# A change to a kernel

A Trainium2 kernel in raw Bass. Each change is traced through the code before it is run; then its result is given, and at the end why.

## The inputs

From the reference program:

~~~python
D_MODEL = 1024
BATCH = 1
SEQ = 256
DEPTH = 2
HEAD_DIM = 64
Q_BLOCK = 128
GLA_HEADS = 4
GLA_DK = 64
GLA_DV = 128
GLA_GATE_RANK = 16
GLA_GATE_TAU = 16.0
GLA_CHUNK = 64
DSA_HEADS = 8
IDX_HEADS = 8
IDX_DIM = 64
DSA_TOPK_MAX = 256
FOX_HEADS = 8
FORGET_BIAS_MEAN = 2.0
DIL_HEADS = 8
DIL_PATTERNS = ((128, 1), (512, 4), (2048, 16))
REL_BUCKETS = 32
REL_MAX_DIST = 2048
REL_HEADS = 8
D_FF = 2816
N_EXPERTS = 8
TOP_K = 2
D_FF_EXPERT = 3584
ALPHA = (2 * DEPTH) ** 0.25
BETA = (8 * DEPTH) ** -0.25
LN_EPS = 1e-5
AB_SPLITS = (GLA_HEADS * GLA_DK, GLA_HEADS * GLA_DK, GLA_HEADS * GLA_DV, GLA_HEADS * GLA_DV, GLA_GATE_RANK,
             DSA_HEADS * HEAD_DIM, DSA_HEADS * HEAD_DIM, DSA_HEADS * HEAD_DIM,
             IDX_HEADS * IDX_DIM, IDX_DIM, IDX_HEADS)
CD_SPLITS = (FOX_HEADS * HEAD_DIM, FOX_HEADS * HEAD_DIM, FOX_HEADS * HEAD_DIM, FOX_HEADS,
             DIL_HEADS * HEAD_DIM, DIL_HEADS * HEAD_DIM, DIL_HEADS * HEAD_DIM)
W_AB = sum(AB_SPLITS)
def setup_inputs(seed=0):
    out = dict(first_inputs(seed))
    for name, value in second_inputs(seed + 1).items():
        if name != "x":
            out[name + "_2"] = value
    return out
def setup_inputs(seed=0):
    import zlib
    import numpy as np
    out = dict(_drawn_inputs(seed))
    spreads = {}
    factors = {'b_gate_a': 4.054,
     'g_norm_a': 8.0,
     'b_forget': 33.664,
     'mix_norm_g_2': 5.167,
     'conv_b_2': 9.813,
     'conv_ln_g_2': 18.81,
     'conv_ln_b_2': 19.562,
     'ffn_norm_g_2': 3.972,
     'final_norm_g_2': 7.738}
    for name, (base, spread) in spreads.items():
        noise = np.random.default_rng([zlib.crc32(name.encode()), seed]).standard_normal(out[name].shape)
        drawn = base * np.exp(spread * noise) if base else spread * noise
        out[name] = jnp.asarray(drawn.astype(out[name].dtype))
    for name, factor in factors.items():
        out[name] = (out[name] * factor).astype(out[name].dtype)
    return out
~~~

## The kernel

This version passes the check below. Parts that the changes do not touch are left out, as marked.

~~~python
import concourse.bass as bass
from concourse import mybir
from contextlib import ExitStack
F32 = mybir.dt.float32
F32R = mybir.dt.float32r
I32 = mybir.dt.int32
U32 = mybir.dt.uint32
ALU = mybir.AluOpType
ACT = mybir.ActivationFunctionType
AX = mybir.AxisListType
P = 128
T = 256
TT = T // P
D = 1024
KT = D // P
# ... lines 16 to 88 left out
def build(nc, x_in, ln_g, ln_b, rel_table, w_in_ab, w_gate_a, b_gate_a, g_norm_a, w_out_ab, w_in_cd,
# ... lines 90 to 93 left out
    ctx = ExitStack()
    with ctx:
        def sb(name, shape, dt=F32):
            return ctx.enter_context(nc.sbuf_tensor(name, shape, dt))
        def sem(name):
            return ctx.enter_context(nc.semaphore(name))
        ring = sb("ring", [P, UNITS, UW])
        x = sb("x", [P, TT, D])
# ... lines 102 to 109 stand in the diff
        y_at = nc.sbuf_base
        y = sb("y", [P, TT, D])
        ysplit = nc.alloc_sbuf_tensor_at("ysplit", [P, 2, D], F32R, offset=y_at)
        ident = sb("ident", [P, P])
        ident_r = sb("ident_r", [P, P], F32R)
        cum = sb("cum", [P, TT, T])
        causal = sb("causal", [P, T])
        iota = sb("iota", [P, P])
# ... lines 118 to 123 left out
        third_low_at = nc.sbuf_base
        tq = sb("tq", [P, 4, T])
        nr = sb("nr", [P, TT, 512])
        wl3 = nc.alloc_sbuf_tensor_at("wl3", [P, UW], F32R, offset=third_low_at)
        tk = sb("tk", [P, 4, T])
        nv_at = nc.sbuf_base
        nv = sb("nv", [P, TT, 512])
        nv_r = nc.alloc_sbuf_tensor_at("nv_r", [P, TT, 512], F32R, offset=nv_at)
# ... lines 132 to 139 left out
        score_at = nc.sbuf_base
        score = sb("score", [P, TT, T])
        keymask = nc.alloc_sbuf_tensor_at("keymask", [P, TT, T], F32R, offset=score_at)
        lg = sb("lg", [P, 2, 512])
        third_at = nc.sbuf_base
        pr = sb("pr", [P, 2, 512])
        pT = sb("pT", [P, 2, 512])
        wh3 = nc.alloc_sbuf_tensor_at("wh3", [P, UW], F32R, offset=third_at)
# ... lines 148 to 160 left out
        bank = [psum[:, i, :] for i in range(8)]
# ... lines 162 to 171 left out
        wnraw = yf[:, 0:KT * NARROW]
        def early(w):
            return w[:, 0:KT * 152].rearrange("p (k n) -> p k n", k=KT)
        def later(w):
            return w[:, KT * 152:KT * NARROW].rearrange("p (k n) -> p k n", k=KT)
# ... lines 177 to 184 left out
        hs = tk[:, 0:2, :]
        hn = tk[:, 2:4, :]
# ... lines 187 to 274 left out
        m_one = sem("expert_first_product")
        m_two = sem("expert_second_product")
        m_silu = sem("expert_silu")
        m_gate = sem("expert_gated")
        m_tr = sem("expert_hidden_transposed")
        m_high = sem("expert_hidden_upper")
        m_low = sem("expert_hidden_lower")
        unit_used = sem("expert_unit_used")
# ... lines 283 to 288 stand in the diff
        h_low = [sem("gated_lower_0"), sem("gated_lower_1")]
        down_done = [sem("down_done_0"), sem("down_done_1")]
        route_ready = sem("routes_ready")
        trip_ready = sem("trip_ready")
        cur_ready = sem("expert_columns_ready")
        disp_ready = sem("dispatch_ready")
        xe_done = sem("gathered")
        xe_ready = sem("gathered_copied")
# ... lines 297 to 322 left out
        def as_cols(i):
            return ring[:, i, :].rearrange("p (k n) -> p k n", k=KT)
        def as_wide(i):
            return ring[:, i, :].rearrange("p (k n) -> p k n", k=KT // 2)
# ... lines 327 to 347 left out
        def _(sp):
# ... lines 349 to 427 left out
        def _(pe):
# ... lines 429 to 434 left out
            def first_of(ins):
                if freed:
                    ins.then_inc(freed.pop(), 1)
            def split_unit(form):
# ... lines 439 to 441 left out
                if form == "cols":
                    return (w_h.rearrange("p (k n) -> p k n", k=KT), w_l.rearrange("p (k n) -> p k n", k=KT))
# ... lines 444 to 446 left out
            def thirds(o, ws, xs, first, final, turned=False):
                a, b_ = (ws, xs) if not turned else (xs, ws)
                last = pe.matmul(o, a[0], b_[0], start=first, stop=False)
                first_of(last)
                pe.matmul(o, a[0], b_[1], start=False, stop=False)
                return pe.matmul(o, a[1], b_[0], start=False, stop=final)
# ... lines 453 to 458 left out
            def proj_transposed(middle=None):
                ps = step_bank()
                h_, l_ = split_unit("cols")
                for c in range(2):
# ... lines 463 to 465 left out
                    for k in range(KT):
                        need(k)
                        last = thirds(ps[:, c * T:(c + 1) * T], (h_[:, k, n], l_[:, k, n]), (xTh[:, k, :], xTl[:, k, :]),
                                      k == 0, k == KT - 1)
                last.then_inc(step_done, 1)
                split_done()
            def proj_natural(middle=None):
                ps = step_bank()
                h_, l_ = split_unit("cols")
                for t in range(TT):
# ... lines 476 to 478 left out
                    for k in range(KT):
                        last = thirds(ps[:, t * 256:(t + 1) * 256], (h_[:, k, :], l_[:, k, :]), (xTh[:, k, m], xTl[:, k, m]),
                                      k == 0, k == KT - 1, turned=True)
                last.then_inc(step_done, 1)
                split_done()
            def narrow(part, c0, n):
                ps = step_bank()
                for k in range(KT):
                    need(k)
                    last = thirds(ps[0:n, 0:T], (part(wnh)[:, k, c0:c0 + n], part(wnl)[:, k, c0:c0 + n]), (xTh[:, k, :], xTl[:, k, :]),
                                  k == 0, k == KT - 1)
                last.then_inc(step_done, 1)
                pe.wait_ge(step_evac, steps[0])
                ps = step_bank()
                for t in range(TT):
                    last = pe.transpose(ps[:, t * n:(t + 1) * n], nt[0:n, t * P:(t + 1) * P], ident[0:n, 0:n])
                last.then_inc(step_done, 1)
            def transposes(src, n=None, ks=range(KT)):
                for t in range(TT):
                    if n == 0:
                        pe.wait_ge(x_in_sem[t], 16)
                    for k in ks:
# ... lines 501 to 504 left out
                        first_of(last)
# ... lines 506 to 509 left out
            def need(k):
                if fresh and k % 2 == 0:
                    before, ks = fresh[0]
                    pe.wait_ge(tr_low, before + (k - ks[0]) // 2 + 1)
# ... lines 514 to 516 left out
            def group_scores(g, q, k, forget=False, masked=False):
# ... lines 518 to 522 left out
                for hh in range(2):
# ... lines 524 to 526 left out
                    first_of(last)
# ... lines 528 to 532 left out
            def group_turn(g, to, before):
                G, t, hp, n = step_of(g)
                pe.wait_ge(a_exp, g + 1)
                if before > 0:
                    pe.wait_ge(a_pT, before)
                for hh in range(2):
                    for s in range(t + 1):
                        last = pe.transpose(to[:, (2 * hh + s) * P:(2 * hh + s + 1) * P],
                                            pr[:, g % 2, hh * T + s * P:hh * T + (s + 1) * P], ident[:, :])
                        first_of(last)
                last.then_inc(a_tr, 1)
            def group_values(g, v, to, freed_by):
# ... lines 545 to 550 left out
                for hh in range(2):
                    h = 2 * hp + hh
                    o = t * 256 + (2 * (g % 2) + hh) * HD
                    for s in range(t + 1):
                        last = pe.matmul(to[:, o:o + HD], pT[:, g % 2, (2 * hh + s) * P:(2 * hh + s + 1) * P],
                                         v[:, s, h * HD:(h + 1) * HD], start=(s == 0), stop=(s == t))
                        first_of(last)
                last.then_inc(a_pv, 1)
            def trio_scores(g):
# ... lines 560 to 563 left out
                for pair in range(2 if r == 0 else 1):
                    hp = 2 * (G % 2) + (pair if r == 0 else r - 1)
                    for hh in range(2):
# ... lines 567 to 572 left out
                        first_of(last)
                last.then_inc(a_scores, 1)
            def trio_turn(g):
                pe.wait_ge(a_exp, g + 1)
                pe.wait_ge(a_pT, g)
                for c in range(4):
                    c_ = slice(c * P, (c + 1) * P)
                    last = pe.transpose(bank[2][:, c_], pr[:, g % 2, c_], ident[:, :])
                    first_of(last)
                last.then_inc(a_tr, 1)
            def trio_values(g):
# ... lines 584 to 588 left out
                for h in range(4) if r == 0 else range(2 * r - 2, 2 * r):
                    t = int(r > 0)
                    for s in range(t + 1):
# ... lines 592 to 595 left out
                        first_of(last)
                last.then_inc(a_pv, 1)
            def turn_out(j, to, groups, scored):
# ... lines 599 to 601 left out
                for kk in range(2):
                    for t in range(TT):
                        last = pe.transpose(to[:, kk * T + t * P:kk * T + (t + 1) * P],
                                            u[:, t, (2 * j + kk) * P:(2 * j + kk + 1) * P], ident[:, :])
                        first_of(last)
                last.then_inc(o_turned, 1)
            def out_unit(j, turned, middle=None):
                h_, l_ = split_unit("rows")
                pe.wait_ge(o_low, turned)
                for i, (kk, t, n) in enumerate([(kk, t, n) for kk in range(2) for t in range(TT) for n in range(2)] if j < 3 else
# ... lines 612 to 616 left out
                    xs = (uTh[:, k, m], uTl[:, k, m]) if k < 4 else (xTh[:, k, m], xTl[:, k, m])
                    c = slice(n * 512, (n + 1) * 512)
                    last = thirds(bank[4 + 2 * t + n][:, :], (h_[:, kk, c], l_[:, kk, c]), xs,
                                  k == 0, k == KT - 1, turned=True)
                    if k == KT - 1:
                        last.then_inc(sums_part if t + n < 2 else sums_done, 1)
                split_done()
                sums[0] += j == 3
            def up(s, ft, shift=0):
# ... lines 626 to 641 stand in the diff
                pe.wait_ge(h_low[s], 2 * c + 2 + shift)
                for f, t, n in ([(f, t, n) for t in range(TT) for n in range(2) for f in range(2)] if final else
                                [(f, t, n) for f in range(2) for t in range(TT) for n in range(2)]):
                    m = slice(t * P, (t + 1) * P)
                    n_ = slice(n * 512, (n + 1) * 512)
                    last = thirds(bank[4 + 2 * t + n][:, :], (h_[:, f, n_], l_[:, f, n_]),
                                  (hTh[:, c % 2, f, m], hTl[:, c % 2, f, m]),
                                  first and f == 0, final and f == 1, turned=True)
                    if final and f == 1 and t + n < 2:
# ... lines 651 to 674 left out
            for i, w in enumerate((0, 0, 1)):
                ps = step_bank()
                pe.matmul(ps[0:8, 0:REL], rel[:, w, :], onehot[:, i, :], start=True, stop=True).then_inc(step_done, 1)
# ... lines 678 to 680 left out
            for c0, n in ((0, 24), (24, P)):
                ps = step_bank()
                for k in range(KT):
                    last = thirds(ps[0:n, 0:T], (early(wnh)[:, k, c0:c0 + n], early(wnl)[:, k, c0:c0 + n]),
                                  (xTh[:, k, :], xTl[:, k, :]), k == 0, k == KT - 1)
                last.then_inc(step_done, 1)
            pe.wait_ge(step_evac, steps[0] - 1)
            ps = step_bank()
            for t in range(TT):
                last = pe.transpose(ps[:, t * 24:(t + 1) * 24], nt[0:24, t * P:(t + 1) * P], ident[0:24, 0:24])
            last.then_inc(step_done, 1)
            pe.wait_ge(consts_in, CONSTS)
            ps = step_bank()
            for t in range(TT):
                pe.matmul(ps[:, t * T:(t + 1) * T], nt[0:16, t * P:(t + 1) * P], wgate[:, :], start=True, stop=False)
                last = pe.matmul(ps[:, t * T:(t + 1) * T], ones[0:1, :], bgate[:, :], start=False, stop=True)
            last.then_inc(step_done, 1)
            def index_scores(i):
# ... lines 699 to 703 left out
                for hh in range(2):
                    rows = slice(HD * hh, HD * hh + HD)
                    last = pe.matmul(bank[hh][:, 0:n], ta[rows, hp, t * P:(t + 1) * P], kiT[rows, 0:n], start=True, stop=True)
                    first_of(last)
                last.then_inc(idx_scores, 1)
            def gate_sums():
                pe.wait_ge(ls_b, 1)
                ps = step_bank()
                for c in range(2):
                    for t in range(TT):
                        last = pe.matmul(ps[:, c * T:(c + 1) * T], gnat[:, t, c * P:(c + 1) * P], cum[:, t, :],
                                         start=(t == 0), stop=(t == 1))
                        first_of(last)
                last.then_inc(step_done, 1)
            def gla_products():
                pe.wait_ge(idx_relu, 8)
                pe.wait_ge(gla_ops, 1)
                for h in range(4):
# ... lines 722 to 732 left out
                    ):
                        last = pe.matmul(o, kk, qq, start=True, stop=True)
                        first_of(last)
                    last.then_inc(gla_A, 1)
            def gla_outputs():
                pe.wait_ge(gla_Am, 4)
                pe.wait_ge(step_evac, 14)
                for h in range(4):
                    v_ = slice(h * P, (h + 1) * P)
                    first_of(pe.matmul(bank[4][:, v_], gA[:, h, 0:P], nw[:, 0, v_], start=True, stop=True))
# ... lines 743 to 805 left out
            for w in range(12):
# ... lines 807 to 815 left out
                if w == 2:
                    pe.wait_ge(ls_b, 2)
                    ps = step_bank()
                    for t in range(TT):
                        last = pe.matmul(ps[0:8, 0:T], lf[:, t * 8:(t + 1) * 8], cum[:, t, :], start=(t == 0), stop=(t == 1))
                        if t == 0:
                            first_of(last)
# ... lines 823 to 835 left out
            ps = step_bank()
            pe.matmul(ps[:, 0:8], cum[:, 0, 0:P], chosen[:, 0:8], start=True, stop=True)
            pe.matmul(ps[:, 8:16], cum[:, 0, P:T], chosen[:, 0:8], start=True, stop=False)
            pe.matmul(ps[:, 8:16], cum[:, 1, P:T], chosen[:, 8:16], start=False, stop=True)
            pe.matmul(ps[0:1, 16:24], ones[:, 0:1], chosen[:, 0:8], start=True, stop=False)
            pe.matmul(ps[0:1, 16:24], ones[:, 0:1], chosen[:, 8:16], start=False, stop=True).then_inc(step_done, 1)
            def gather(n):
                pe.wait_ge(disp_ready, n)
                for k in range(KT):
                    for t in range(TT):
                        last = pe.matmul(bank[6 + k // 4][:, (k % 4) * P:(k % 4 + 1) * P], x[:, t, k * P:(k + 1) * P],
                                         disp[:, t, :], start=(t == 0), stop=(t == 1))
                        first_of(last)
# ... lines 849 to 861 left out
            def unit(form):
                u_, loads, i, n = halves.place()
                pe.wait_ge(taken[0][u_], loads)
                k = KT // 2 if form == "wide" else 2
                return (upper_half[i].rearrange("p (k n) -> p k n", k=k), lower_half[i].rearrange("p (k n) -> p k n", k=k))
            def expert_up(c, w, j, e):
                if c >= 1 and j == 0:
                    pe.wait_ge(m_gate if w else m_silu, e * NCH_M + c)
                h_, l_ = unit("wide")
                for kk in range(4):
                    k = 4 * j + kk
                    last = thirds(bank[w][:, :], (h_[:, kk, :], l_[:, kk, :]), (xTh[:, k, 0:P], xTl[:, k, 0:P]),
                                  k == 0, k == KT - 1, turned=True)
# ... lines 875 to 877 left out
            def expert_turn(c, e):
# ... lines 879 to 881 left out
                for f in range(4):
                    last = pe.transpose(bank[2 + c % 2][:, f * P:(f + 1) * P], mg[:, f * P:(f + 1) * P], ident[:, :])
                    if f == 0:
                        first_of(last)
                last.then_inc(m_tr, 1)
            def expert_down(c, e):
                for j in range(2):
                    h_, l_ = unit("rows")
                    if j == 0:
                        pe.wait_ge(m_low, e * NCH_M + (c + 1))
                    for kk in range(2):
                        f = 2 * j + kk
                        for n in range(2):
                            n_ = slice(n * 512, (n + 1) * 512)
                            last = thirds(bank[4 + n][:, :], (h_[:, kk, n_], l_[:, kk, n_]),
# ... lines 897 to 901 left out
            def scatter(n, t, b):
                pe.wait_ge(ye_ready, 2 * n)
                for h_ in range(2):
                    c = slice(h_ * 512, (h_ + 1) * 512)
                    first_of(pe.matmul(bank[b + h_][:, :], dispT[:, t * P:(t + 1) * P], ysplit[:, 0, c], start=True, stop=False))
# ... lines 907 to 936 left out
            first_of(pe.transpose(bank[0][:, 0:P], ident[:, :], ident[:, :]))
# ... lines 938 to 941 left out
            for i in range(4):
                if i == 0:
                    ps = step_bank()
                last = pe.transpose(ps[:, i * 32:(i + 1) * 32], convw[:, i * P:(i + 1) * P], ident[0:32, 0:32])
# ... lines 946 to 979 left out
            for t in range(TT):
                for c in range(4):
                    last = pe.transpose(bank[1 + t][:, c * P:(c + 1) * P], ta[:, c, t * P:(t + 1) * P], ident[:, :])
                    first_of(last)
# ... lines 984 to 995 left out
        def _(act):
# ... lines 997 to 1006 left out
            def upper(after=None, count=0):
                u_, loads, i, n = halves.place()
                s_ = halves.s
                act.wait_ge(landed[s_][u_], loads * 16)
                if after is not None:
                    act.wait_ge(after, count)
                elif not isinstance(n, int) or n >= 2:
                    act.wait_ge(split_used[s_], n - 1)
                act.activation(upper_half[i], ring[:, u_, :], ACT.Copy).then_inc(hi_ready[s_], 1)
            def copy_transposed(gs=range(4)):
                for g in gs:
                    trs[0] += 1
                    act.wait_ge(tr_done, trs[0])
                    act.activation(xTh[:, 2 * g:2 * g + 2, :], bank[g].rearrange("p (k t) -> p k t", k=2),
                                   ACT.Copy).then_inc(tr_evac, 1)
# ... lines 1022 to 1026 left out
            def copy_step(dst, func=ACT.Copy, scale=1.0):
                act.activation(dst, step_out().rearrange("p (k t) -> p k t", k=2), func,
                               scale=scale).then_inc(step_evac, 1)
            def log_sigmoid_parts(ps, z, a):
                link(act.activation(z, ps, ACT.Copy))
# ... lines 1032 to 1046 left out
            def group_copy(g, of):
# ... lines 1048 to 1053 left out
                act.activation(dst, src, ACT.Copy).then_inc(a_pT, 1)
# ... lines 1055 to 1062 left out
                                          bias=negmax[:, 4 * (g % 2) + h:4 * (g % 2) + h + 1], accum_out=rsum[:, col:col + 1])
                last.then_inc(a_exp, 1)
            def trio_copy(g):
                act.wait_ge(a_tr, g + 1)
                act.wait_ge(a_pv, g - 1)
                act.activation(pT[:, g % 2, :], bank[2][:, :], ACT.Copy).then_inc(a_pT, 1)
            def out_upper(j, of, turned):
                act.wait_ge(o_turned, turned)
# ... lines 1071 to 1084 stand in the diff
                    if c >= 2 and f == 0:
                        act.wait_ge(down_done[s], c - 1 + shift_half[0])
                    act.activation(hTh[:, c % 2, f, :], hn[:, f, :], ACT.Copy).then_inc(h_high[s], 1)
            shift_half = [0]
            def deviations(n, of, spare):
                for t in range(TT):
                    c = 4 * t
                    act.wait_ge(sums_ready, 2 * n + t + 1)
                    link(act.activation(stat[:, c + 3:c + 4], stat[:, c:c + 1], ACT.Identity, bias=stat[:, c + 1:c + 2]))
                    link(act.activation(stat[:, c + 2:c + 3], stat[:, c + 3:c + 4], ACT.Copy, scale=1.0 / D))
                    act.activation(spare[:, t, :], of[:, t, :], ACT.Square, bias=stat[:, c + 2:c + 3], scale=-1.0,
                                   accum_out=ms[:, t:t + 1]).then_inc(dev_ready, 1)
            def ffn(s):
# ... lines 1098 to 1108 left out
                if s == 0:
                    upper()
# ... lines 1111 to 1115 left out
            act.activation(ident_r[:, :], ident[:, :], ACT.Copy)
            copy_transposed()
            upper()
            for i in range(3):
                act.activation(relrow[:, i, :], step_out()[0:8, 0:REL], ACT.Copy).then_inc(step_evac, 1)
            upper()
            act.wait_ge(small_in, 96)
            act.activation(wnh[:, :], wnraw, ACT.Copy).then_inc(narrow_hi, 1)
# ... lines 1124 to 1131 left out
            upper()
            copy_step(ta[:, 2:4, :])
            upper()
            act.activation(nt[:, :], step_out()[0:24, 0:T], ACT.Copy).then_inc(step_evac, 1)
            act.activation(kiT[:, :], step_out()[:, 0:T], ACT.Copy).then_inc(step_evac, 1)
            act.activation(wi[:, :, :], step_out()[:, 0:48].rearrange("p (t n) -> p t n", t=2)[:, :, 16:24], ACT.Copy)\
# ... lines 1138 to 1181 left out
            for w in range(2, AB_UNITS):
# ... lines 1183 to 1197 left out
                else:
                    copy_step(nr[:, :, half_], ACT.Silu)
                upper()
# ... lines 1201 to 1204 left out
            for j in range(2):
                ab_gap(24 + 2 * j)
                upper()
                ab_gap(25 + 2 * j)
            ab_gap(28)
            upper()
            deviations(0, y, u)
            upper(sums_done, 1)
# ... lines 1213 to 1215 left out
            upper(down_done[0], NCH_D)
# ... lines 1217 to 1227 left out
            for w in range(12):
# ... lines 1229 to 1238 left out
                upper()
                if w == 2:
                    act.activation(nfT, step_out()[0:8, 0:T], ACT.Copy, scale=-1.0).then_inc(step_evac, 1)
                if w >= 3:
                    cd_gap(2 * w - 5)
            for j in range(2):
                cd_gap(18 + 2 * j)
                upper()
                cd_gap(19 + 2 * j)
            cd_gap(22)
            upper()
            deviations(2, y, u)
            upper(a_done, 6)
            copy_transposed()
            act.activation(nt[0:8, :], step_out()[0:8, 0:T], ACT.Copy).then_inc(step_evac, 1)
            act.activation(rl, step_out()[:, 0:16], ACT.Copy).then_inc(step_evac, 1)
            act.wait_ge(gate_ask, 1)
            act.activation(e2[:, 2:4], e2[:, 0:2], ACT.Exp).then_inc(gate_got, 1)
            ps = step_out()
            link(act.activation(slot, ps[:, 0:16], ACT.Copy))
            act.activation(counts[0:1, :], ps[0:1, 16:24], ACT.Copy).then_inc(step_evac, 1)
            def gathered(n):
                for i in range(2):
                    act.wait_ge(xe_done, n * 2 + (i - 1))
                    act.activation(xTh[:, 4 * i:4 * i + 4, 0:P], bank[6 + i].rearrange("p (k t) -> p k t", k=4),
                                   ACT.Copy).then_inc(xe_ready, 1)
            def turned(n):
                act.wait_ge(pt_done, n)
                act.activation(dispT[:, :], bank[6][:, 0:T], ACT.Copy)
                act.activation(slotg[:, :], bank[7][:, 0:1], ACT.Copy).then_inc(pt_ready, 1)
# ... lines 1269 to 1271 left out
            def expert_silu(c, e):
# ... lines 1273 to 1275 left out
                act.activation(mh, bank[0][:, :], ACT.Silu).then_inc(m_silu, 1)
            def expert_copy(c, e):
# ... lines 1278 to 1280 left out
                act.activation(mTh[:, c % 2, :, :], bank[2 + c % 2].rearrange("p (f t) -> p f t", f=4),
                               ACT.Copy).then_inc(m_high, 1)
            def expert_out(n):
                for h_ in range(2):
                    act.activation(ysplit[:, 0, h_ * 512:(h_ + 1) * 512], bank[4 + h_][:, :], ACT.Copy, scale=slotg[:, 0:1])\
# ... lines 1286 to 1288 left out
            with act.Fori(0, trips) as e:
                halves.at(0, LENGTHS[0] + AHEAD - 1, e * L_BODY, e * (L_BODY // UNITS))
                upper(unit_used, e * L_BODY + 1)
# ... lines 1292 to 1306 left out
            upper(unit_used, trips * L_BODY + 1)
# ... lines 1308 to 1318 left out
            act.activation(cw[:, :, :], step_out()[:, 0:P].rearrange("p (c j) -> p c j", c=4), ACT.Copy)\
# ... lines 1320 to 1327 left out
            for w in range(10):
# ... lines 1329 to 1331 left out
                if w < 4:
                    copy_step((ta, tb)[w % 2][:, 2 * (w // 2):2 * (w // 2) + 2, :], (ACT.Copy, ACT.Sigmoid)[w % 2])
# ... lines 1334 to 1339 left out
                if w == 0:
                    upper(split_used[0], LENGTHS[0] + 1)
                elif w == 2:
                    upper(split_used[0], LENGTHS[0] + 3)
                elif w > 2:
                    upper()
# ... lines 1346 to 1349 left out
            upper()
            b2_gap(18)
            out_upper(1, bank[0], 10)
            for t in range(TT):
                act.wait_ge(conv_n, t + 1)
                act.activation(u[:, t, 512:1024], nr[:, t, :], ACT.Silu).then_inc(conv_out, 1)
            out_upper(2, bank[3], 11)
            out_upper(3, bank[0], 12)
            upper()
            upper()
            squares([(x2_ready, i + 1) for i in range(4)])
            upper(sums_done, 3)
# ... lines 1362 to 1365 left out
        def _(dve):
# ... lines 1367 to 1376 left out
            def lower():
                u_, _, i, n = halves.place()
                s_ = halves.s
                dve.wait_ge(hi_ready[s_], n + 1)
                dve.tensor_tensor(lower_half[i], ring[:, u_, :], upper_half[i].bitcast(F32), ALU.subtract)\
                   .then_inc(taken[s_][u_], 1)
            trs = [0]
            def lower_transposed(gs=range(4)):
                for g in gs:
# ... lines 1386 to 1388 left out
                    dve.tensor_tensor(xTl[:, k, :], bank[g].rearrange("p (k t) -> p k t", k=2),
                                      xTh[:, k, :].bitcast(F32), ALU.subtract).then_inc(tr_low, 1)
            events = [0]
            def residual_half(t, h_, dst, alpha, done, n, *total):
# ... lines 1393 to 1399 left out
                return dve.scalar_tensor_tensor(dst[:, t, s_], x[:, t, s_], alpha, bank[4 + 2 * t + h_][:, :],
                                                ALU.mult, ALU.add,
# ... lines 1402 to 1413 left out
            def layer_norm(src, *sums):
# ... lines 1415 to 1422 left out
                def variance(t):
                    dve.wait_ge(dev_ready, 2 * n + t + 1)
                    asked.append(ask_for(t, dve.tensor_scalar(e2[:, t:t + 1], ms[:, t:t + 1], 1.0 / D, LN_EPS, ALU.mult, ALU.add)))
                def centred(t):
                    link(dve.scalar_tensor_tensor(src[:, t, :], src[:, t, :], stat[:, 4 * t + 2:4 * t + 3], w[:, 0, :],
                                                  ALU.subtract, ALU.mult))
                def normed(t, h_):
                    s_ = slice(h_ * 512, (h_ + 1) * 512)
                    dve.scalar_tensor_tensor(x[:, t, s_], src[:, t, s_], rstd[:, t:t + 1], w[:, 1, s_],
                                             ALU.mult, ALU.add).then_inc(x_ready if t else x_half, 1)
# ... lines 1433 to 1447 left out
            def mean_square(n_sq, t):
                dve.wait_ge(rms_sq, 4 * n_sq + 2 * t + 2)
                c = 4 + 2 * t
                squares_asked.append(ask_for(t, dve.tensor_scalar(e2[:, t:t + 1], ms[:, c:c + 1], ms[:, c + 1:c + 2],
                                                                  RMS_EPS, ALU.add, ALU.add)))
            def rms_norm(dst, n_sq, signals, *sums):
# ... lines 1454 to 1456 left out
                def scaled(t, h_):
                    s_ = slice(h_ * 512, (h_ + 1) * 512)
                    dve.scalar_tensor_tensor(dst[:, t, s_], x[:, t, s_], rstd[:, t:t + 1], w[:, s_],
                                             ALU.mult, ALU.mult).then_inc(signals[t], 1)
# ... lines 1461 to 1477 left out
            def group_add(g, add):
# ... lines 1479 to 1482 left out
                link(dve.tensor_tensor(pairs(lg[:, g % 2, :], n), psum[:, 0:2, 0:n], add(hp, T - n), ALU.add))
                dve.tensor_reduce(negmax[:, 2 * (g % 2):2 * (g % 2) + 2], pairs(lg[:, g % 2, :], n),
                                  AX.X, ALU.max, negate=True).then_inc(a_max, 1)
            def group_normed(G, c0, of, used=None):
# ... lines 1487 to 1489 left out
                dve.tensor_tensor(u[:, :, c0:c0 + 256].rearrange("p t (h d) -> p t h d", h=4),
                                  of.rearrange("p (t h d) -> p t h d", t=2, h=4),
                                  r.rearrange("p (t h) -> p t h", t=2).unsqueeze(3).broadcast_to([P, TT, 4, HD]),
                                  ALU.mult).then_inc(a_done, 1)
            def trio_add(g):
# ... lines 1495 to 1497 left out
                if r == 0:
                    link(dve.tensor_tensor(lg[:, g % 2, :].rearrange("p (q b n) -> p q b n", q=2, b=2),
                                           psum[:, 0:2, 0:T].rearrange("p b (q n) -> p q b n", q=2),
                                           bias[:, 4 * (G % 2):4 * (G % 2) + 4, P:T].rearrange("p (q b) n -> p q b n", q=2), ALU.add))
                else:
                    hp = 2 * (G % 2) + r - 1
                    link(dve.tensor_tensor(pairs(lg[:, g % 2, :], T), psum[:, 0:2, 0:T], bias[:, 2 * hp:2 * hp + 2, :], ALU.add))
                n = 4 if r == 0 else 2
                dve.tensor_reduce(negmax[:, 4 * (g % 2):4 * (g % 2) + n], lg[:, g % 2, :].rearrange("p (h n) -> p h n", h=n),
                                  AX.X, ALU.max, negate=True).then_inc(a_max, 1)
            def out_lower(j, of, turned):
                dve.wait_ge(o_high, turned)
                k = slice(2 * j, 2 * j + 2)
                high, low = (uTh, uTl) if j < 2 else (xTh, xTl)
                dve.tensor_tensor(low[:, k, :], of.rearrange("p (k t) -> p k t", k=2),
                                  high[:, k, :].bitcast(F32), ALU.subtract).then_inc(o_low, 1)
# ... lines 1514 to 1528 stand in the diff
                    dve.tensor_tensor(hTl[:, c % 2, f, :], hn[:, f, :], hTh[:, c % 2, f, :].bitcast(F32), ALU.subtract)\
                       .then_inc(h_low[s], 1)
            def ffn(s):
                gates(s, 0, 1)
                gates(s, 1, 1)
                n0 = halves.n
                with dve.Fori(0, 4) as r:
                    halves.at(s, n0, r * 6, r)
                    gates(s, 2, 2, r * 4)
# ... lines 1538 to 1550 left out
            for _ in range(2):
                lower()
            dve.wait_ge(narrow_hi, 1)
            dve.tensor_tensor(wnl[:, :], wnraw, wnh[:, :].bitcast(F32), ALU.subtract).then_inc(narrow_lo, 1)
            for _ in range(2):
                lower()
            log_sigmoid(gz[:, :, :], ga_[:, :, :], gnat[:, :, :], 1)
            def index_sum(i):
                t, hp, n = i // 4, i % 4, P * (i // 4 + 1)
                dve.wait_ge(idx_relu, i + 1)
                for hh in range(2):
                    r = lg[:, i % 2, hh * T:hh * T + n]
                    w = wi[:, t, 2 * hp + hh:2 * hp + hh + 1]
                    if hp == 0 and hh == 0:
                        last = dve.tensor_scalar(score[:, t, 0:n], r, w, None, ALU.mult)
                    else:
                        last = dve.scalar_tensor_tensor(score[:, t, 0:n], r, w, score[:, t, 0:n], ALU.mult, ALU.add)
                    link(last)
                dve.nop().then_inc(idx_acc, 1)
            def top_keys(t, first, final):
                n = P * (t + 1)
                if t == 0 and first == 0 or final == 0:
                    link(dve.tensor_tensor(score[:, t, 0:n], score[:, t, 0:n], causal[:, T - n:T], ALU.add))
                for _ in range(first, final):
                    link(dve.max(top8, score[:, t, 0:n]))
                    link(dve.match_replace(score[:, t, 0:n], top8, score[:, t, 0:n], TAKEN))
                if final == TOPK // 8:
                    dve.tensor_scalar(keymask[:, t, 0:n], score[:, t, 0:n], 10.0 * NEG * 1e7, NEG, ALU.is_gt, ALU.mult)\
                       .then_inc(mask_ready, 1)
            def gla_operands():
                dve.wait_ge(gla_exp, 4)
                dve.wait_ge(step_evac, 12)
                dve.tensor_tensor(gq[:, :, :], gq[:, :, :], tb[:, 0:2, :], ALU.mult)
                dve.tensor_tensor(gk[:, :, :], gk[:, :, :], tb[:, 2:4, :], ALU.mult)
                dve.tensor_tensor(gqo[:, :, 64:T], gqo[:, :, 64:T], tb[:, 0:2, 64:T], ALU.mult)
                for j in (1, 2, 3):
                    o = 64 * (j * (j - 1) // 2)
                    last = dve.tensor_tensor(gko[:, :, o:o + 64 * j], gko[:, :, o:o + 64 * j], tb[:, 2:4, 0:64 * j], ALU.mult)
                last.then_inc(gla_ops, 1)
            def gla_masked():
                dve.wait_ge(rel_out, 48)
                for h in range(4):
                    dve.wait_ge(gla_A, h + 1)
                    dve.tensor_tensor(gA[:, h, 0:T], bank[h][:, 0:T], cum[:, 0, :], ALU.mult)
                    dve.tensor_tensor(gA[:, h, T:384], bank[h][:, T:384], cum[:, 1, P:T], ALU.mult).then_inc(gla_Am, 1)
            def gla_weighted(i):
                dve.wait_ge(step_evac, 18 + i)
                v4 = nr[:, :, 256 * i:256 * i + 256].rearrange("p t (h d) -> p t h d", h=2)
                link(dve.tensor_tensor(v4, v4, gnorm[:, :].unsqueeze(1).unsqueeze(1).broadcast_to([P, TT, 2, P]), ALU.mult))
            def gla_variance():
                for t in range(TT):
                    dve.wait_ge(gla_sq, t + 1)
                    link(dve.tensor_reduce(ms[:, 4 * t:4 * t + 4], y[:, t, 0:512].rearrange("p (h d) -> p h d", h=4),
                                           AX.X, ALU.add))
                return ask_for(0, dve.tensor_scalar(e2[:, 0:8], ms[:, 0:8], 1.0 / P, LN_EPS, ALU.mult, ALU.add))
            def gla_normed(asked):
                dve.wait_ge(rs_got, asked)
                for t in range(TT):
                    v4 = nr[:, t, :].rearrange("p (h d) -> p h d", h=4)
                    link(dve.tensor_tensor(v4, v4, rstd8[:, 4 * t:4 * t + 4].unsqueeze(2).broadcast_to([P, 4, P]), ALU.mult))
                    last = dve.tensor_tensor(u[:, t, 0:512], nr[:, t, :], bank[4 + t][:, :], ALU.mult)
                last.then_inc(gla_done, 1)
            gla_asked = []
            def ab_gap(i):
                if i == 4:
                    dve.wait_ge(step_evac, 12)
                    for c in range(2):
                        dve.tensor_scalar(ngc[:, c, 0:4], gT[:, c, 31:T:64], -1.0, None, ALU.mult)
                        last = dve.tensor_scalar(ngc[:, c, 4:7], gT[:, c, 63:T - 64:64], -1.0, None, ALU.mult)
# ... lines 1620 to 1645 left out
            for w in range(2, AB_UNITS):
                ab_gap(2 * w - 4)
                ab_gap(2 * w - 3)
                lower()
            for j in range(2):
                ab_gap(24 + 2 * j)
                ab_gap(25 + 2 * j)
                lower()
# ... lines 1654 to 1657 left out
            lower()
# ... lines 1659 to 1661 left out
            for _ in range(3):
                lower()
# ... lines 1664 to 1676 left out
            lower()
            for w in range(3, 12):
                cd_gap(2 * w - 6)
                cd_gap(2 * w - 5)
                lower()
            for j in range(2):
                cd_gap(18 + 2 * j)
                cd_gap(19 + 2 * j)
                lower()
# ... lines 1686 to 1701 left out
            dve.tensor_tensor(chosen, oh1, oh2, ALU.add).then_inc(route_ready, 1)
            dve.wait_ge(gate_got, 1)
            link(dve.tensor_scalar(ms[:, 0:2], e2[:, 2:4], 1.0, None, ALU.add))
            link(dve.reciprocal(ms[:, 2:4], ms[:, 0:2]))
            link(dve.tensor_tensor(ms[:, 4:6], e2[:, 2:4], ms[:, 2:4], ALU.mult))
            both(lambda t, s8: dve.tensor_scalar(comb[:, s8], oh1[:, s8], ms[:, 2 + t:3 + t], None, ALU.mult))
            both(lambda t, s8: dve.scalar_tensor_tensor(comb[:, s8], oh2[:, s8], ms[:, 4 + t:5 + t], comb[:, s8],
                                                        ALU.mult, ALU.add))
# ... lines 1710 to 1714 left out
            for r in range(2):
                both(lambda t, s8: dve.tensor_scalar(table[:, r * 8:r * 8 + 8, t], slot[:, s8], -1.0 - P * r, None, ALU.add))
            def dispatch(e):
                dve.tensor_copy(cur[:, :], table[:, bass.ds(e, 1), :].rearrange("p a n -> p (a n)")).then_inc(cur_ready, 1)
                dve.wait_ge(cur_ready, e + 1)
                for t in range(TT):
                    last = dve.tensor_scalar(disp[:, t, :], iota[:, :], cur[:, t:t + 1], cur[:, 2 + t:3 + t],
                                             ALU.is_equal, ALU.mult)
                last.then_inc(disp_ready, 1)
            def lower_gathered(n):
                for i in range(2):
                    dve.wait_ge(xe_ready, n * 2 + (i - 1))
                    k = slice(4 * i, 4 * i + 4)
                    dve.tensor_tensor(xTl[:, k, 0:P], bank[6 + i].rearrange("p (k t) -> p k t", k=4),
                                      xTh[:, k, 0:P].bitcast(F32), ALU.subtract).then_inc(xe_low, 1)
            def expert_gate(c, e):
# ... lines 1731 to 1734 left out
                dve.tensor_tensor(mg, mh, bank[1][:, :], ALU.mult).then_inc(m_gate, 1)
            dispatch(0)
            link(dve.tensor_reduce(trip_f[0:1, 0:1], counts[0:1, :], AX.X, ALU.max))
            link(dve.tensor_scalar(trip_f[0:1, 1:2], trip_f[0:1, 0:1], P + 0.5, float(NE), ALU.is_gt, ALU.mult))
            dve.tensor_scalar(trip_i[:, :], trip_f[0:1, 1:2], float(NE), None, ALU.add).then_inc(trip_ready, 1)
# ... lines 1740 to 1748 left out
            def scatter_add(e, i, b=(6, 6)):
# ... lines 1750 to 1752 left out
                dve.tensor_tensor(s_, s_, bank[b[t] + n][:, :], ALU.add).then_inc(sc_added, 1)
# ... lines 1754 to 1765 left out
            def expert_out(n):
                for h_ in range(2):
                    c = slice(h_ * 512, (h_ + 1) * 512)
                    dve.wait_ge(ye_high, n * 2 + (h_ + 1))
                    dve.scalar_tensor_tensor(ysplit[:, 1, c], bank[4 + h_][:, :], slotg[:, 0:1], ysplit[:, 0, c].bitcast(F32),
                                             ALU.mult, ALU.subtract).then_inc(ye_ready, 1)
# ... lines 1772 to 1805 left out
            def glu():
                dve.wait_ge(step_evac, STEPS_GLU)
                dve.tensor_tensor(upad[:, 0:2, CONV - 1:], ta[:, 0:2, :], tb[:, 0:2, :], ALU.mult).then_inc(conv_in, 1)
# ... lines 1809 to 1864 left out
            for t in range(TT):
# ... lines 1866 to 1868 left out
                dve.scalar_tensor_tensor(nr[:, t, :], nr[:, t, :], rstd[:, t:t + 1], convb,
                                         ALU.mult, ALU.add).then_inc(conv_n, 1)
# ... lines 1871 to 1881 left out
        def _(pool):
# ... lines 1883 to 1901 left out
            def lower(s_, n):
                halves.at(s_, n)
                u_, _, i, n = halves.place()
                pool.wait_ge(hi_ready[s_], n + 1)
                pool.tensor_tensor(lower_half[i], ring[:, u_, :], upper_half[i].bitcast(F32), ALU.subtract)\
                    .then_inc(taken[s_][u_], 1)
# ... lines 1908 to 1950 left out
            pool.tensor_tensor(upad[:, 2:4, CONV - 1:], ta[:, 2:4, :], tb[:, 2:4, :], ALU.mult).then_inc(conv_in, 1)
# ... lines 1952 to 2003 left out
~~~

## The check

Each version is built for the chip and then run in the instruction-level simulator with its race detector on. The run must end, and the outputs must be finite and agree with the reference within bounds. A version can fail by a data race, a semaphore race, a deadlock, NaN or inf, wrong values, a read of memory that it has not written, or a refusal by the build. The simulator fills memory that was never written with NaN and refuses most reads of bytes that still belong to an earlier tile.

## Change 1, to the kernel above

~~~diff
--- before.py
+++ after.py
@@ -102,8 +102,10 @@
         u = sb("u", [P, TT, D])
         wh = sb("wh", [P, 2, UW], F32R)
         wl = sb("wl", [P, 2, UW], F32R)
+        xT_at = nc.sbuf_base
         xTh = sb("xTh", [P, KT, T], F32R)
         xTl = sb("xTl", [P, KT, T], F32R)
+        xT_both = nc.alloc_sbuf_tensor_at("xT_both", [P, 2, KT, T], F32R, offset=xT_at)
         wnh = sb("wnh", [P, KT * NARROW], F32R)
         wnl = sb("wnl", [P, KT * NARROW], F32R)
         lnw = sb("lnw", [P, 2, D])
@@ -283,6 +285,11 @@
         m_down = sem("expert_down_done")
         xe_low = sem("gathered_lower")
         up_done = [sem("hidden_ready_0"), sem("hidden_ready_1")]
+        one_done = [sem("hidden_gate_parts_0"), sem("hidden_gate_parts_1")]
+        up_added = [sem("hidden_gate_sums_0"), sem("hidden_gate_sums_1")]
+        one_copied = [sem("hidden_gate_copied_0"), sem("hidden_gate_copied_1")]
+        up_copied = [sem("hidden_up_copied_0"), sem("hidden_up_copied_1")]
+        gate_sum = [sem("hidden_up_sums_0"), sem("hidden_up_sums_1")]
         silu_done = [sem("silu_ready_0"), sem("silu_ready_1")]
         gated = [sem("gated_0"), sem("gated_1")]
         h_high = [sem("gated_upper_0"), sem("gated_upper_1")]
@@ -626,16 +633,16 @@
                 for w in range(2):
                     h_, l_ = split_unit("cols")
                     for f in range(2):
-                        ps = bank[(ft + f) % 4]
-                        if w == 0 and ft + f >= 4:
-                            pe.wait_ge(gated[s], ft + f - 3 + shift)
+                        ps = bank[2 * w + f]
+                        if ft > 0:
+                            pe.wait_ge((gated if w else up_added)[s], ft + f - 1 + shift)
                         m = slice(f * P, (f + 1) * P)
                         for k in range(KT):
                             need(k)
-                            last = thirds(ps[:, w * T:(w + 1) * T], (h_[:, k, m], l_[:, k, m]), (xTh[:, k, :], xTl[:, k, :]),
-                                          k == 0, k == KT - 1)
-                        if w == 1:
-                            last.then_inc(up_done[s], 1)
+                            first_of(pe.matmul(ps.rearrange("p (a t) -> p a t", a=2), h_[:, k, m], xT_both[:, :, k, :],
+                                               start=k == 0, stop=False))
+                            last = pe.matmul(ps[:, 0:T], l_[:, k, m], xTh[:, k, :], start=False, stop=k == KT - 1)
+                        last.then_inc((up_done if w else one_done)[s], 1)
                     split_done()
             def down(s, c, first, final, shift=0):
                 h_, l_ = split_unit("rows")
@@ -1071,14 +1078,23 @@
                 dst = uTh[:, 2 * j:2 * j + 2, :] if j < 2 else xTh[:, 2 * j:2 * j + 2, :]
                 act.activation(dst, of.rearrange("p (k t) -> p k t", k=2), ACT.Copy).then_inc(o_high, 1)
             def silus(s, c, before, shift=0):
-                for _ in range(before):
+                for _ in range(before - 1):
                     upper()
                 ft = 2 * c
                 for f in range(2):
+                    act.wait_ge(one_done[s], ft + f + 1 + shift)
+                    if c >= 1:
+                        act.wait_ge(gated[s], ft + f - 1 + shift)
+                    act.activation(hs[:, f, :], bank[f][:, T:2 * T], ACT.Copy).then_inc(one_copied[s], 1)
+                upper()
+                for f in range(2):
+                    act.wait_ge(up_added[s], ft + f + 1 + shift)
+                    act.activation(hs[:, f, :], hs[:, f, :], ACT.Silu).then_inc(silu_done[s], 1)
+                for f in range(2):
                     act.wait_ge(up_done[s], ft + f + 1 + shift)
-                    if ft + f >= 2:
-                        act.wait_ge(gated[s], ft + f - 1 + shift)
-                    act.activation(hs[:, f, :], bank[(ft + f) % 4][:, 0:T], ACT.Silu).then_inc(silu_done[s], 1)
+                    if c >= 1:
+                        act.wait_ge(h_low[s], ft + f - 1 + shift)
+                    act.activation(hn[:, f, :], bank[2 + f][:, T:2 * T], ACT.Copy).then_inc(up_copied[s], 1)
                 upper()
                 for f in range(2):
                     act.wait_ge(gated[s], ft + f + 1 + shift)
@@ -1514,15 +1530,20 @@
             def relative():
                 return lambda hp, lo: bias[:, 2 * hp:2 * hp + 2, lo:T]
             def gates(s, c, before, shift=0):
-                for _ in range(before):
+                for _ in range(before - 1):
                     lower()
                 ft = 2 * c
                 for f in range(2):
+                    dve.wait_ge(one_copied[s], ft + f + 1 + shift)
+                    dve.tensor_tensor(hs[:, f, :], hs[:, f, :], bank[f][:, 0:T], ALU.add).then_inc(up_added[s], 1)
+                lower()
+                for f in range(2):
+                    dve.wait_ge(up_copied[s], ft + f + 1 + shift)
+                    dve.tensor_tensor(hn[:, f, :], hn[:, f, :], bank[2 + f][:, 0:T], ALU.add).then_inc(gate_sum[s], 1)
+                for f in range(2):
+                    dve.wait_ge(gate_sum[s], ft + f + 1 + shift)
                     dve.wait_ge(silu_done[s], ft + f + 1 + shift)
-                    if c >= 1:
-                        dve.wait_ge(h_low[s], ft + f - 1 + shift)
-                    dve.tensor_tensor(hn[:, f, :], hs[:, f, :], bank[(ft + f) % 4][:, T:2 * T], ALU.mult)\
-                       .then_inc(gated[s], 1)
+                    dve.tensor_tensor(hn[:, f, :], hn[:, f, :], hs[:, f, :], ALU.mult).then_inc(gated[s], 1)
                 lower()
                 for f in range(2):
                     dve.wait_ge(h_high[s], ft + f + 1 + shift)
~~~

### Trace

**Step 1. The hunks.**
- Hunk 1 (102): alias `xT_both` [P, 2, KT, T] F32R, placed at `xT_at`, the address where `xTh` is then allocated.
- Hunk 2 (283): five new semaphore pairs: `one_done`, `up_added`, `one_copied`, `up_copied`, `gate_sum`.
- Hunk 3 (`up`): bank becomes `2 * w + f`. Three matmuls per k become two: 512 columns from `xT_both`, then 256 from `xTh` against `l_`. New waits on `up_added` (w=0) and `gated` (w=1).
- Hunk 4 (`silus`): one `upper()` moves between the products. ScalarE copies the right half of banks 0-1 to `hs` and of banks 2-3 to `hn`; Silu runs in place on `hs`.
- Hunk 5 (`gates`): VectorE adds the left halves into `hs` and `hn`, then multiplies. One `lower()` moves.

**Step 2. The alias.** `xTh` and `xTl` are each 8 x 256 x 4 = 8192 bytes per partition, allocated in succession. `xT_both` spans 16384 bytes, so index 0 is `xTh` and index 1 is `xTl`. `xT_both[:, :, k, :]` is [128, 2, 256], with steps of 2048 elements and 1: dim 0 is the partition, and 512 moving columns is the TensorE limit. No SBUF is added.

Could an `xTl` half be unwritten at the read? `need(k)` precedes the wide matmul and waits on `tr_low`, the increment of the instruction that writes `xTl[:, k, :]`. That subtraction reads `xTh`, which ScalarE wrote before it. The bytes are written under the old names at the same addresses.

**Step 3. The sum.** At k=0 the wide matmul has `start=True`, writing h·xh into columns 0:256 and h·xl into 256:512. The narrow one has `start=False` and adds l·xh into 0:256. In the Trainium skill's PSUM page, a start clears the bits of the whole 2 KiB bank, and a write sets those of its columns. All 512 columns are set before the narrow matmul and before k=1, so every later product adds. Banks 0 to 3 hold one group each, so no second start intervenes before the bank is read. Left plus right gives the three old terms.

Columns T:2T never see `stop=True`. Does that spoil the read? The same page says the stop flag has no observable effect and that a synchronised read inside a group is allowed. Any stricter builder check is not visible. The values agree up to rounding order.

**Step 4. First use of the banks, c=0.** Transposes used banks 0-3, one per pair of k. Bank 0 is written at f=0, k=0 after `need(0)`, which covers pair 0's subtraction. The f=0 pass then calls `need` through k=6, covering pairs 1 to 3, so bank 1 at f=1 and banks 2 and 3 at w=1 are read out. The body of `need` is partly left out, but its printed wait counts up with k.

**Step 5. Reuse of banks.** At c=1, ft=2: w=0, f=0 waits `up_added` >= 1 and f=1 waits >= 2. `up_added` comes from VectorE's read of bank f, which followed `one_copied`, so both readers are done. For w=1, `gated` >= 1 and 2: the multiply follows `gate_sum`, which follows `up_copied`, so both reads of bank 2+f are done. In the loop, c=2 with shift 4 (r=1) asks for `up_added` >= 4+0-1+4 = 7, the first tile of chunk 5; the chunk being made is 6. The last chunk, c=10, asks for 19 and 20. ScalarE and VectorE never read one bank together, because VectorE waits on ScalarE's copy of that bank.

**Step 6. `hs` and `hn`.** The copy into `hs[:, f]` at c>=1 waits `gated` >= ft+f-1, so the previous multiply has read it. VectorE's add waits `one_copied`, Silu waits `up_added`, and the multiply waits `silu_done`. For `hn[:, f]`, the copy waits `h_low` >= ft+f-1: the last reader of the old value is the subtraction that increments `h_low`, and it had waited on `h_high`. The add waits `up_copied`. The multiply waits `gate_sum`, VectorE's own semaphore, which closes the same-engine read after write that the VectorE page warns about. ScalarE's copy to `hTh` waits `gated` (printed context). ScalarE's first write of `hn` at c=0 follows `one_done`, hence `tr_low` and the normalisation, so earlier uses of `tk` visible here are past.

**Step 7. Deadlock over the split slots.** `upper` for unit n waits for unit n-2 to be freed, which `first_of` signals on the first matmul of unit n-1. The order of `up` and `down` is left out; the unit counts (1+1, 1+1, 2+1) fit up0, up1, down0, up2, down1 and so on. How many units are prepared beforehand is not printed, so both offsets are run.

One ahead: at c=0, U0 is ready; middle `upper` U1, then U2 needs U1's first matmul, already implied by `up_done`. At c=1, U2 needs `up_added` >= 1, given at c=0; U3, then U4. At c=2, U5 needs down0's first matmul, which waits `h_low` >= 2 and the lowering of U4, both in `gates(1)`. U6 needs U5's first matmul, and U7 needs U6's.

Two ahead: at c=0, middle U2 needs U1's first matmul, which has no bank wait; U3 needs U2's, waiting `up_added` >= 1. At c=1, U5 needs down0's, with `h_low` >= 2. At c=2, U6 needs U5's (`up_added` >= 3), U7 needs U6's (`gated` >= 3), and U8 needs down1's (`h_low` >= 4): all signals of chunk 1.

VectorE's lowers sit at matching places: its middle `lower()` follows `up_added`, which needs only the copies ScalarE makes before its own middle `upper()`. Its last one follows `gated`, whose inputs ScalarE gives before its last `upper()`. No cycle appears.

**Step 8. Remaining checks.** `first_of` is now on the wide matmul, still the first of each unit. `one_done` and `up_done` ride on the narrow last matmul, and matmuls complete in program order, so they cover the wide ones. No instruction carries two increments. Each VectorE add takes one PSUM input and one SBUF input, which is legal; fp32 ScalarE reads of PSUM are legal. Each new semaphore is raised by a single engine in order and only compared with >=. Ten semaphores are added; the full total is not printed against the limit.

**Step 9. Weighing.** No fault was found. The riskiest new access is the wide matmul into a bank that two engines read, closed by `pe.wait_ge((gated if w else up_added)[s], ft + f - 1 + shift)`. Residual doubt lies in the unseen PE order, the unstopped columns and the semaphore total. The forecast is a pass.

Verdict before the run: it passes the check (chance of passing: 86 in 100).

### Result

The version read memory that it had not written, or went out of bounds.

~~~text
RuntimeError: Attempt to read data for sbuf tensor xT_both_49 (id: 13) accessed memory that's potentially conflicting with
  - xTh (line 97, 
~~~

## Trying a fix

The message refuses a read through `xT_both` (id 13) because its bytes still belong to `xTh`; line 97 is the allocating `return` in `sb`, and the text is cut there. The wide matmul reads `xT_both[:, :, k, :]`, but ScalarE writes those bytes as `xTh` and VectorE writes the other half as `xTl`. No instruction writes through `xT_both`, so it never owns them. The line `xT_both = nc.alloc_sbuf_tensor_at(...)` set this off. Printed aliases such as `ysplit` are written under the name that is read. The repair must give writers and readers one tensor. Allocating `xT_both` with its 2 x 8192 bytes and slicing `xTh` and `xTl` from it mends every use at once and keeps the wide matmul. No other new alias is printed; `hs` and `hn` are slices of `tk`.

~~~diff
--- before.py
+++ after.py
@@ -103,8 +103,7 @@
         wh = sb("wh", [P, 2, UW], F32R)
         wl = sb("wl", [P, 2, UW], F32R)
-        xT_at = nc.sbuf_base
-        xTh = sb("xTh", [P, KT, T], F32R)
-        xTl = sb("xTl", [P, KT, T], F32R)
-        xT_both = nc.alloc_sbuf_tensor_at("xT_both", [P, 2, KT, T], F32R, offset=xT_at)
+        xT_both = sb("xT_both", [P, 2, KT, T], F32R)
+        xTh = xT_both[:, 0, :, :]
+        xTl = xT_both[:, 1, :, :]
         wnh = sb("wnh", [P, KT * NARROW], F32R)
         wnl = sb("wnl", [P, KT * NARROW], F32R)
~~~

All three names now reach one tensor, so the wide matmul reads bytes that the same tensor's writes filled, and `need(k)` still orders them. The space stays 16384 bytes per partition. Slices of slices are already used through `bank` and `hs`. The risks are a left-out line that needs `xTh` to be a tensor, and a fault hidden so far in the new PSUM groups or waits. A pass is the likelier outcome. Chance of passing: 82 in 100.

The patched version passed the check.

The run confirms that one owner for all three names is enough. It adds no wait and gives up nothing of the change. The instructions and, likely, the addresses are as before, so the patch only quiets the check; the patched version was not run on a chip.

## Why change 1 failed

The deciding rule comes from the check and the message: bytes belong to the tensor that wrote them, and most reads under another allocation's name are refused, this matmul's among them. Before the change, the printed writers and readers all used `xTh` and `xTl`.

On a chip the alias would likely read the right bytes: the address is the same, and `need(k)` waits on `tr_low`. Not run on a chip.

The trace in hindsight. Step 2 met the fault and closed it wrongly. It reasoned "The bytes are written under the old names at the same addresses" and took equal addresses plus the `tr_low` wait as enough. The check's own text says that the simulator "refuses most reads of bytes that still belong to an earlier tile", and that was the sentence to test the new alias against.

Step 5 also miscounts. With c=2 and shift 4, `ft` plus shift is 8, so the chunk being made is 4, and a count of 7 is the first tile of chunk 3, not chunks 6 and 5. The ordering it argues still holds, and the patched version, with the same `up`, `silus` and `gates`, passed.

Step 7 also misplaces a signal: `h_low` >= 2, which down0 waits for, is reached at the end of `gates` for chunk 0, so "both in `gates(1)`" is wrong for it. The signal comes earlier than stated, so the conclusion of no cycle stands.

Step 9 takes over the error of step 2: it finds no fault and names the wide matmul's write into PSUM as the riskiest new access, while the refused access is that matmul's read of SBUF.

To carry over. When a change adds a second SBUF allocation over bytes already owned by another tensor, find a write under the new name before its first read; for this simulator equal addresses and correct semaphores are not enough, whereas views of one tensor, with the same semaphores, pass.
